# A change to a kernel

A Trainium2 kernel in raw Bass. Each change is traced through the code before it is run; then its result is given, and at the end why.

## The inputs

From the reference program:

~~~python
D_MODEL = 1024
BATCH = 1
SEQ = 512
DEPTH = 2
GRID_W = 64
CTX_LEN = 256
HEAD_DIM = 64
N_HEADS_A = 8
N_KV_A = 2
N_HEADS_B = 8
N_HEADS_C = 8
N_KV_C = 2
MIX_WIDTH = HEAD_DIM * (N_HEADS_A + N_HEADS_B + N_HEADS_C)
Q_BLOCK = 128
NB_ROWS = 8
NB_COLS = 16
WINDOW = 128
ROPE_THETA = 10000.0
EPS = 1e-6
IN_SIZES = (
    N_HEADS_A * HEAD_DIM, N_KV_A * HEAD_DIM, N_KV_A * HEAD_DIM,
    N_HEADS_B * HEAD_DIM, N_HEADS_B * HEAD_DIM, N_HEADS_B * HEAD_DIM,
    N_HEADS_C * HEAD_DIM, N_KV_C * HEAD_DIM, N_KV_C * HEAD_DIM,
    MIX_WIDTH,
)
IN_WIDTH = sum(IN_SIZES)
N_EVEN = (DEPTH + 1) // 2
N_ODD = DEPTH // 2
RNN_WIDTH = D_MODEL // 2
LRU_HEADS = 8
LRU_HEAD_DIM = RNN_WIDTH // LRU_HEADS
LRU_CONV = 4
LRU_C = 8.0
LRU_A_MIN = 0.9
LRU_A_MAX = 0.999
HYENA_WIDTH = D_MODEL // 2
HYENA_ORDER = 2
HYENA_SHORT_CONV = 3
FILTER_EMB = 33
FILTER_HIDDEN = 64
HYENA_DECAY_TARGET = 1e-2
HYENA_FAST_PCT = 0.3
HYENA_SLOW_PCT = 1.5
HYENA_SHIFT = 0.05
CONF_KERNEL = 31
N_MOD = 6
def setup_inputs(seed=0):
    out = dict(first_inputs(seed))
    for name, value in second_inputs(seed + 1).items():
        if name != "x":
            out[name + "_2"] = value
    return out
def setup_inputs(seed=0):
    import zlib
    import numpy as np
    out = dict(_drawn_inputs(seed))
    spreads = {}
    factors = {'q_norm_a': 8.0,
     'k_norm_a': 8.0,
     'rpb_b': 8.0,
     'sink_c': 8.0,
     'conv_a_b_2': 3.457,
     'lru_br_2': 64.0,
     'lru_bi_2': 38.52,
     'conv_b_b_2': 7.634,
     'cf_b1_2': 8.0,
     'cf_dw_b_2': 8.0,
     'cf_ln_g_2': 2.8,
     'cf_ln_b_2': 33.04,
     'cf_b2_2': 24.26,
     'norm2_g_2': 2.72}
    for name, (base, spread) in spreads.items():
        noise = np.random.default_rng([zlib.crc32(name.encode()), seed]).standard_normal(out[name].shape)
        drawn = base * np.exp(spread * noise) if base else spread * noise
        out[name] = __import__('jax').numpy.asarray(drawn.astype(out[name].dtype))
    for name, factor in factors.items():
        out[name] = (out[name] * factor).astype(out[name].dtype)
    return out
~~~

## The kernel

This version passes the check below. Parts that the changes do not touch are left out, as marked.

~~~python
import numpy as np
import concourse.bass as bass
from concourse import mybir
from contextlib import ExitStack
P = 128
D = 1024
KT = D // P
N = 512
NC = 256
NA = N + NC
TT = N // P
DEPTH = 2
HD = 64
GRID_W = 64
ROWS = N // GRID_W
N_EXPERTS = 16
CAP = 2 * N // N_EXPERTS
EPS = 1e-6
RING = 6
# ... lines 20 to 25 stand in the diff
VECTORS = [("norm_w", 16), ("final_norm_w", 8), ("norm1_g", 16), ("norm2_g", 16), ("final_g", 8),
           ("qn", 2), ("kn", 2), ("sink", 16), ("mod_b", 288), ("cvec", 32), ("conv_a_w", 16),
           ("conv_a_b", 4), ("lru_br", 8), ("lru_bi", 8), ("lru_lam", 8), ("conv_b_w", 36),
           ("conv_b_b", 12), ("filt_b1", 1), ("filt_b2", 1), ("filt_f0", 1), ("filt_f1", 1),
           ("filt_bias", 8), ("cf_b1", 16), ("cf_dw_w", (2 * TAPS + 1) * 8), ("cf_dw_b", 8),
           ("cf_ln_g", 8), ("cf_ln_b", 8), ("cf_b2", 8), ("iota", CAP), ("kscale", 4)]
NV = sum(n for _, n in VECTORS)
# ... lines 33 to 39 left out
NK = sum(n for _, n in CONSTS)
# ... lines 41 to 92 left out
def unit_order():
    first = [("ada", 0, u) for u in range(12)]
    mods = {1: [("ada", 1, u) for u in range(12)], 2: [("w_mod", 0, u) for u in range(24)],
            3: [("w_mod", 1, u) for u in range(24)]}
    for layer in range(DEPTH):
        u = 0
        for item in schedule(layer)[1]:
            if item[0] in ("k", "q"):
                first.append(("w_in", layer, u))
                u += 1
# ... lines 103 to 109 stand in the diff
    return first, second
class Count:
    def __init__(self):
        self.big = self.pt = 0
        self.seen = {}
# ... lines 115 to 117 left out
    def next(self, name, k=1):
        self.seen[name] = self.seen.get(name, 0) + k
        return self.value(self.seen[name], self.per.get(name, 0))
    def next_big(self):
        self.big += 1
        return self.big - 1
# ... lines 124 to 126 left out
    def fills(self, k):
        return self.value(k + 1, self.per.get("big", 0))
    def over(self, k):
        return self.value(k // 2 + 1, self.per.get("big", 0) // 2)
# ... lines 131 to 148 left out
def build(nc, A):
    F = mybir.dt.float32
# ... lines 151 to 157 left out
    with ExitStack() as ctx:
# ... lines 159 to 164 left out
        HT = sb("HT", [P, KT, NA])
# ... lines 166 to 171 left out
        RS = sb("RS", [P, NA])
# ... lines 173 to 175 left out
        BIG = [pb(f"BIG{s}", [P, 1024]) for s in range(2)]
# ... lines 177 to 182 left out
        def vec(name, a, n=1):
            return VEC[:, VOFF[name] + a:VOFF[name] + a + n]
# ... lines 185 to 203 left out
        at = Arena()
        U = at(12, NA)
        Q = at(2, NA)
        K = at(2, NA)
# ... lines 208 to 210 left out
        SG = at(2, NA)
        PROB = at(2, NA + 1)
        PTS = at(2, NA)
        RB = at(2, HD)
        BIAS = at(BIAS_SLOTS, 16 * HD)
# ... lines 216 to 240 stand in the diff
        FSMALL = RS[:, 0:640]
        HARG, HRND = const("cos"), const("sin")
        HID = sine_net
        hyena_slots = [(len(first_units) - 4 - len(HYENA_UNITS) + x) % RING for x in range(len(HYENA_UNITS))]
        FILT_W3 = W[:, hyena_slots[0], :]
# ... lines 246 to 248 left out
        HTF = HT[:, :, :].rearrange("p a b -> p (a b)")
        FS, FD, UT = (HTF[:, x * 2048:(x + 1) * 2048].rearrange("p (a b) -> p a b", b=N) for x in range(3))
        at = Arena()
# ... lines 252 to 255 left out
        at = Arena()
# ... lines 257 to 271 left out
        def sem(name):
            return ctx.enter_context(nc.semaphore(name))
# ... lines 274 to 277 left out
        unit_used = sem("unit_used")
        big_filled = sem("big_filled")
        big_free = [sem("big_free0"), sem("big_free1")]
# ... lines 281 to 300 left out
        act_chain = sem("act_chain")
        dve_chain = sem("dve_chain")
        pads_ready = sem("pads_ready")
        xa_ready = sem("xa_ready")
        hy_ready = sem("hy_ready")
        lam_exp = sem("lam_exp")
        decay_ready = sem("decay_ready")
        lru_gates = sem("lru_gates")
# ... lines 309 to 315 stand in the diff
        sin_ready = sem("sin_ready")
        filt_ready = sem("filt_ready")
        spec_ready = sem("spec_ready")
        glu_sig = sem("glu_sig")
        dw_base = sem("dw_base")
# ... lines 321 to 349 left out
        def _(sp):
            sp.dma_start(CONST[:, :], A["consts"]).then_inc(consts_loaded, 16)
            sp.dma_start(VEC[:, :], A["vecs"]).then_inc(consts_loaded, 16)
            def load(n, src):
                if n >= RING:
                    sp.wait_ge(unit_used, n - RING + 1)
                sp.dma_start(W[:, n % RING, :], src).then_inc(unit_loaded[n % RING], 16)
            def stream(base, source, count, start):
                done = start
                rounds = (count - done) // RING
                with sp.Fori(0, rounds) as i:
                    for s in range(RING):
                        n = base + done + s
                        sp.wait_ge(unit_used, i * RING + (n - RING + 1))
# ... lines 364 to 368 left out
            def experts(layer, base):
                srcs = [A[w][layer].rearrange("e (q k p) n -> (e q) p k n", k=2, p=P)
                        for w in ("exp_w1", "exp_w3", "exp_w2")]
                with sp.Fori(0, MOE_PAIRS) as i:
                    for s in range(MOE_UNITS):
                        which, q, expert = s // 8, s % 8 // 2, s % 2
                        n = base + s
                        sp.wait_ge(unit_used, i * MOE_UNITS + (n - RING + 1))
# ... lines 377 to 388 left out
            for k in range(KT):
                sp.wait_ge(out_ready, k + 1)
                sp.dma_start(A["out"][:, k, :], HT[:, k, 0:N]).then_inc(out_stored, 16)
            sp.wait_ge(out_stored, 16 * KT)
        @block.gpsimd
        def _(pool):
# ... lines 395 to 404 left out
            pool.dma_start(FSMALL, A["filt_small"]).then_inc(hyena_loaded, 16)
# ... lines 406 to 409 left out
        def _(pe):
            me = Count()
            unit = {"n": 0, "open": 0}
            def mm(out, lhsT, rhs, start, stop):
                ins = pe.matmul(out, lhsT, rhs, start=start, stop=stop)
                if unit["open"]:
                    assert not (start and stop)
                    ins.then_inc(unit_used, unit["open"])
                    unit["open"] = 0
                return ins
            def next_unit():
                n = unit["n"]
                unit["n"] += 1
                per = 16 * MOE_UNITS // RING
                pe.wait_ge(unit_loaded[n % RING], me.value(16 * (n // RING + 1), per))
                return W[:, n % RING, :]
            def unit_done():
                unit["open"] += 1
# ... lines 428 to 479 left out
            def attention(layer):
# ... lines 481 to 487 left out
                for what, x in order:
# ... lines 489 to 515 left out
                    elif what == "g":
                        project(w, slice(P, 2 * P), HT, nq)
                        unit_done()
# ... lines 519 to 594 left out
                        pe.wait_ge(sums_inverted, me.next("sums_inverted"))
                        pe.matmul(OP[:, P:2 * P], RB.rearrange("p h d -> p (h d)"), const("ident"),
                                  start=True, stop=True).then_inc(o_filled, 1)
                pe.wait_ge(y_ready, y_before[layer] + len(steps) // 2)
                for m in range(KT):
# ... lines 600 to 641 stand in the diff
                pe.wait_ge(sin_ready, me.next("sin_ready"))
                for o in range(2):
                    for t in range(TT):
                        k_use = me.next_big()
                        if k_use >= 2:
                            pe.wait_ge(big_free[k_use % 2], me.over(k_use - 2))
                        for way in range(2):
                            c = (o * 2 + way) * 512
                            ins = pe.matmul(BIG[k_use % 2][:, way * N:way * N + N], HID[0:65, t * P:t * P + P],
                                            FILT_W3[0:65, c:c + 512], start=True, stop=True)
                            if way == 0 and unit["open"]:
                                ins.then_inc(unit_used, unit["open"])
                                unit["open"] = 0
# ... lines 655 to 671 left out
                    if o == 0:
                        pe.wait_ge(hy_ready, 12)
                    else:
                        pe.wait_ge(big_free[conv_use % 2], me.over(conv_use))
                    for half in range(2):
# ... lines 677 to 679 left out
                        for t in range(2):
                            for c in range(4):
                                tok = (2 * half + t) * P
                                last = pe.transpose(BIG[k_use % 2][:, t * N + c * P:t * N + c * P + P],
                                                    HY[:, c, tok:tok + P], const("ident"))
# ... lines 685 to 714 left out
                for _ in HYENA_UNITS:
                    unit_done()
                pe.wait_ge(big_free[conv_use % 2], me.over(conv_use))
                pe.wait_ge(big_free[(conv_use - 1) % 2], me.over(conv_use - 1))
                for u in range(4):
                    w = next_unit().rearrange("p (k n) -> p k n", k=KT)
                    for half in range(2):
# ... lines 722 to 757 left out
            def experts(layer):
# ... lines 759 to 808 left out
                with pe.Fori(0, MOE_PAIRS) as i:
# ... lines 810 to 829 left out
                    for t in range(TT):
                        ins = pe.transpose(PT[:, t * P:t * P + P],
                                           GONEH[:, t, :, :].rearrange("p a b -> p (a b)"), const("ident"))
                        if t == 0:
                            ins.then_inc(unit_used, unit["open"])
# ... lines 835 to 852 left out
                    for m2 in range(4):
# ... lines 854 to 856 left out
                        for half in range(2):
# ... lines 858 to 860 left out
                            if m == 0:
                                last.then_inc(unit_used, unit["open"])
# ... lines 863 to 886 left out
        def _(act):
            me = Count()
            def norm(n, updates, shift):
                for k in range(KT):
                    if updates:
                        act.wait_ge(big_free[updates[k] % 2], me.over(updates[k]))
                    act.activation(HT[:, k, 0:n], XC[:, k, 0:n], ACT.Square).then_inc(squares, 1)
                k_use = me.next_big()
                act.wait_ge(big_filled, me.fills(k_use))
# ... lines 896 to 898 left out
                act.activation(RS[:, 0:n], RS[:, 0:n], ACT.Exp, scale=-0.5).then_inc(rs_ready, 1)
                if shift is None:
                    return
                for k in range(KT):
                    act.wait_ge(h_scaled, me.next("h_scaled"))
                    ins = act.activation(HT[:, k, 0:N], HT[:, k, 0:N], ACT.Identity, bias=shift(k, 0))
                    if n > N:
                        ins = act.activation(HT[:, k, N:n], HT[:, k, N:n], ACT.Identity, bias=shift(k, 1))
                    ins.then_inc(h_ready, 1)
            def attention(layer):
# ... lines 909 to 912 left out
                for what, x in order:
                    if what == "mod_rows":
                        mod_rows()
                    elif what in ("k", "q"):
# ... lines 917 to 921 left out
                        act.wait_ge(big_filled, me.fills(k_use))
                        dst = K[:, kv % 2, 0:n] if what == "k" else Q[:, x % 2, 0:n]
                        scale = HD ** -0.5 if what == "q" and kind != "A" else 1.0
                        act.activation(dst, BIG[k_use % 2][:, 0:n], ACT.Copy, scale=scale)\
                            .then_inc(big_free[k_use % 2], 1)
                        raw = (k_use, dst, n)
# ... lines 928 to 932 left out
                    elif what == "g":
                        k_use = me.next_big()
                        act.wait_ge(big_filled, me.fills(k_use))
                        act.activation(GATE_T[:, 0:nq], BIG[k_use % 2][:, 0:nq], ACT.Tanh, scale=0.5)\
                            .then_inc(gate_tanh, 1)
                    elif what.startswith("norm_"):
                        n = NA if what == "norm_k" else nq
                        k_use = me.next_big()
                        act.wait_ge(big_filled, me.fills(k_use))
                        scale, bias = (1.0 / HD, 0) if what == "norm_k" else (1.0, 1)
                        act.activation(SQT[:, 0:n], BIG[k_use % 2][:, 0:n], ACT.Ln, bias=EPSC[:, bias:bias + 1],
                                       scale=scale).then_inc(big_free[k_use % 2], 1)
                        act.wait_ge(big_free[k_use % 2], me.over(k_use))
                        act.activation(SQT[:, 0:n], SQT[:, 0:n], ACT.Exp, scale=-0.5).then_inc(qk_rs, 1)
# ... lines 947 to 957 left out
                    elif what == "E":
# ... lines 959 to 962 left out
                        act.activation(PROB[:, x % 2, 0:b - a], BIG[k_use % 2][:, a:b], ACT.Exp,
                                       bias=STAT[:, x % 4:x % 4 + 1],
                                       accum_out=STAT[:, 4 + x % 4:5 + x % 4]).then_inc(big_free[k_use % 2], 1)
                    elif what == "T":
# ... lines 967 to 970 left out
                        act.activation(PTS[:, x % 2, 0:w], PT[:, 0:w], ACT.Copy).then_inc(pt_free, 1)
# ... lines 972 to 976 left out
            def mod_rows():
                k_use = me.next_big()
                act.wait_ge(big_filled, me.fills(k_use))
# ... lines 980 to 982 left out
                act.activation(RS[:, :], BIG[k_use % 2][:, 0:NA], ACT.Copy).then_inc(big_free[k_use % 2], 1)
            mod_waits = [False]
            def square(raw):
                k_use, dst, n = raw
                act.wait_ge(big_free[k_use % 2], me.over(k_use))
# ... lines 988 to 993 stand in the diff
                    act.activation(XAR[:, t, 1:1 + N], BIG[k_use % 2][:, 0:N], ACT.Copy)
                    act.activation(CXR[:, t, 1:1 + NC], BIG[k_use % 2][:, N:NA], ACT.Copy)\
                        .then_inc(big_free[k_use % 2], 1)
                for t in range(4):
                    k_use = me.next_big()
# ... lines 999 to 1043 stand in the diff
                        k_use = me.next_big()
                        act.wait_ge(big_filled, me.fills(k_use))
                        for part in range(2):
                            ins = act.activation(KF[:, part * 4 + f, :], BIG[k_use % 2][:, part * N:part * N + N],
                                                 ACT.Copy, scale=vec("kscale", f))
                        ins.then_inc(big_free[k_use % 2], 1)
                    for half in range(2):
                        k_use = me.next_big()
                        act.wait_ge(big_filled, me.fills(k_use))
                        act.activation(UT[:, 2 * half:2 * half + 2, :],
                                       BIG[k_use % 2][:, :].rearrange("p (a b) -> p a b", b=N), ACT.Copy)\
# ... lines 1055 to 1059 left out
            def conformer():
                for j in range(KT):
                    k_use = me.next_big()
                    act.wait_ge(big_filled, me.fills(k_use))
                    act.activation(CSIG[:, j % 2, :], BIG[k_use % 2][:, N:1024], ACT.Sigmoid,
                                   bias=vec("cf_b1", KT + j)).then_inc(glu_sig, 1)
                    act.wait_ge(big_free[k_use % 2], me.over(k_use))
                    act.activation(CY[:, j, :], CU[:, j, :], ACT.Identity, bias=vec("cf_dw_b", j),
                                   scale=vec("cf_dw_w", TAPS * KT + j)).then_inc(dw_base, 1)
                mean_use = me.big
                me.big += 1
                for k in range(KT):
# ... lines 1072 to 1075 left out
                    act.activation(HT[:, k, 0:N], CY[:, k, :], ACT.Square).then_inc(squares, 1)
                k_use = me.next_big()
                act.wait_ge(big_filled, me.fills(k_use))
                act.activation(RS[:, 0:N], BIG[k_use % 2][:, 0:N], ACT.Ln, bias=EPSC[:, 0:1], scale=1.0 / D)\
                    .then_inc(big_free[k_use % 2], 1)
                act.wait_ge(big_free[k_use % 2], me.over(k_use))
                act.activation(RS[:, 0:N], RS[:, 0:N], ACT.Exp, scale=-0.5).then_inc(rs_ready, 1)
                for k in range(KT):
                    act.wait_ge(ln_scaled, me.next("ln_scaled"))
                    act.activation(CU[:, k, :], CY[:, k, :], ACT.Silu, bias=vec("cf_ln_b", k)).then_inc(h_ready, 1)
                uses = list(range(me.big, me.big + KT))
                for k in range(KT):
# ... lines 1088 to 1090 left out
                    act.wait_ge(big_filled, me.fills(k_use))
                    act.activation(CFT[:, k % 2, :], BIG[k_use % 2][:, 0:N], ACT.Identity,
                                   bias=vec("cf_b2", k)).then_inc(cf_add, 1)
                return uses
            def experts(layer):
                act.wait_ge(pt_free, me.pt_over(me.pt))
                act.activation(PROBS, PROBS, ACT.Exp).then_inc(logits_exp, 1)
                for t in range(TT):
                    k_use = me.next_big()
                    act.wait_ge(big_filled, me.fills(k_use))
                    act.activation(HTOK[:, t, :], BIG[k_use % 2][:, :], ACT.Copy).then_inc(big_free[k_use % 2], 1)
                me.pt += 3
                def gathered():
                    k_use = me.next_big()
                    act.wait_ge(big_filled, me.fills(k_use))
                    act.activation(XS.rearrange("p a b -> p (a b)"), BIG[k_use % 2][:, :], ACT.Copy)\
                        .then_inc(big_free[k_use % 2], 1)
                gathered()
                with act.Fori(0, MOE_PAIRS) as i:
# ... lines 1110 to 1112 left out
                    act.wait_ge(big_filled, me.fills(k_use))
# ... lines 1114 to 1118 left out
                    act.activation(HXT.rearrange("p a b -> p (a b)"), PT[:, :], ACT.Copy).then_inc(pt_free, 1)
                    k_use = me.next_big()
                    act.wait_ge(big_filled, me.fills(k_use))
                    act.activation(YK, BIG[k_use % 2][:, :], ACT.Copy).then_inc(big_free[k_use % 2], 1)
# ... lines 1123 to 1126 left out
            act.activation(CCS[:, 0:32], vec("cvec", 0, 32), ACT.Silu).then_inc(cvec_ready, 1)
# ... lines 1128 to 1150 left out
        def _(dve):
            me = Count()
            def link(ins):
                ins.then_inc(dve_chain, 1)
                dve.wait_ge(dve_chain, me.next("dve_chain"))
# ... lines 1156 to 1175 left out
            def add_gated(n, gates):
                for m in range(KT):
                    k_use = me.next_big()
                    dve.wait_ge(big_filled, me.fills(k_use))
# ... lines 1180 to 1184 left out
            def attention(layer):
# ... lines 1186 to 1189 left out
                for what, x in order:
# ... lines 1191 to 1197 left out
                    elif what == "v":
                        k_use = me.next_big()
                        dve.wait_ge(big_filled, me.fills(k_use))
                        dve.tensor_copy(V[:, kv % 2, :, :].rearrange("p a b -> p (a b)"),
                                        BIG[k_use % 2][:, 0:NA]).then_inc(big_free[k_use % 2], 1)
                    elif what == "g":
                        k_use = me.next_big()
                        dve.wait_ge(big_filled, me.fills(k_use))
                        dve.wait_ge(gate_tanh, me.next("gate_tanh"))
                        dve.scalar_tensor_tensor(SG[:, x % 2, 0:nq], GATE_T[:, 0:nq], 1.0,
                                                 BIG[k_use % 2][:, 0:nq], ALU.add, ALU.mult)\
                            .then_inc(big_free[k_use % 2], 1)
                    elif what.startswith("norm_"):
                        me.big += 1
                        dve.wait_ge(qk_rs, me.next("qk_rs"))
                        dst, n, w = (K[:, kv % 2, :], NA, "kn") if what == "norm_k" else (Q[:, x % 2, :], nq, "qn")
                        dve.scalar_tensor_tensor(dst[:, 0:n], dst[:, 0:n], vec(w, layer), SQT[:, 0:n],
                                                 ALU.mult, ALU.mult).then_inc(qk_normed, 1)
                        dve.wait_ge(qk_normed, me.next("qk_normed"))
                    elif what.startswith("rope_"):
                        dst = K[:, kv % 2, 0:N] if what == "rope_k" else Q[:, x % 2, 0:N]
                        k_use = me.next_big()
                        dve.wait_ge(big_filled, me.fills(k_use))
                        dve.tensor_tensor(ROPE_T, BIG[k_use % 2][:, 0:N], const("sin"), ALU.mult)\
                            .then_inc(big_free[k_use % 2], 1)
                        link(dve.tensor_tensor(dst, dst, const("cos"), ALU.mult))
                        dve.wait_ge(big_free[k_use % 2], me.over(k_use))
                        dve.tensor_tensor(dst, dst, ROPE_T, ALU.add).then_inc(qk_roped, 1)
                    elif what == "S":
# ... lines 1227 to 1229 left out
                        dve.wait_ge(big_filled, me.fills(k_use))
                        out = BIG[k_use % 2]
                        if kind == "B" and t < TT:
# ... lines 1233 to 1236 left out
                            ins = dve.tensor_tensor(out[:, 0:N], out[:, 0:N], BIAS[:, head % BIAS_SLOTS, a:a + N], ALU.add)
# ... lines 1238 to 1242 left out
                        if kind == "C":
                            a, b = score_span(kind, t)
                            if t < TT:
                                if t > 0:
                                    link(dve.tensor_tensor(out[:, a:a + P], out[:, a:a + P], const("mprev"), ALU.add))
                                if t < TT - 1:
                                    link(dve.tensor_tensor(out[:, N - P:N], out[:, N - P:N], const("mnext"), ALU.add))
                            head = j + 4 * h
                            link(dve.tensor_copy(out[:, NA:NA + 1], vec("sink", 8 * layer + head)))
# ... lines 1252 to 1272 left out
            def convolve(dst, raw, n, taps, weight, bias):
                link(dve.tensor_scalar(dst, raw[:, 0:n], weight(0), bias, ALU.mult, ALU.add))
                for j in range(1, taps):
                    ins = dve.scalar_tensor_tensor(dst, raw[:, j:j + n], weight(j), dst, ALU.mult, ALU.add)
                    if j < taps - 1:
                        link(ins)
                return ins
            def even_layer():
                for t in range(4):
                    k_use = me.next_big()
                    dve.wait_ge(big_filled, me.fills(k_use))
                    dve.wait_ge(big_free[(me.big - 1) % 2], me.over(me.big - 1))
                    link(convolve(XAC[:, t, :], XAR[:, t, :], N, 4, lambda j: vec("conv_a_w", j * 4 + t),
                                  vec("conv_a_b", t)))
# ... lines 1287 to 1318 stand in the diff
                link(dve.reciprocal(s, q))
                link(dve.tensor_tensor(s, s, e, ALU.mult))
                link(dve.tensor_tensor(s2, s, s, ALU.mult))
                link(dve.tensor_scalar(q, s2, 1.0 / 15, None, ALU.mult))
                for odd in (13, 11, 9, 7, 5, 3):
                    link(dve.scalar_tensor_tensor(q, q, 1.0 / odd, s2, ALU.add, ALU.mult))
                link(dve.scalar_tensor_tensor(q, q, 1.0, s, ALU.add, ALU.mult))
                link(dve.tensor_scalar(s2, vec("lru_lam", 0, 8), -1.0, 0.0, ALU.mult, ALU.max))
# ... lines 1327 to 1356 stand in the diff
                                                         ALU.mult, ALU.add)
                        else:
                            link(dve.tensor_tensor_scan(h[:, NA - 1:N - 1:-1], a[:, NA - 1:N - 1:-1],
# ... lines 1360 to 1370 stand in the diff
                        k_use = me.next_big()
                        dve.wait_ge(big_filled, me.fills(k_use))
                        out = BIG[k_use % 2]
                        fwd, bwd = FS[:, t, :], KF[:, t, :]
                        link(dve.tensor_tensor(fwd, out[:, 0:N], WIN[:, t, :], ALU.mult))
# ... lines 1376 to 1381 left out
                        dve.tensor_tensor(fwd, fwd, bwd, ALU.add).then_inc(filt_ready, 1)
# ... lines 1383 to 1387 left out
                    for f in range(4):
                        k_use = me.next_big()
                        dve.wait_ge(big_filled, me.fills(k_use))
# ... lines 1391 to 1404 left out
                        dve.tensor_tensor(zs, zs, t1, ALU.add).then_inc(spec_ready, 1)
                        dve.wait_ge(spec_ready, me.next("spec_ready"))
                    for c in range(4):
                        k_use = me.next_big()
                        dve.wait_ge(big_filled, me.fills(k_use))
                        u = HY[:, c, :]
                        link(dve.scalar_tensor_tensor(u, u, vec("filt_bias", o * 4 + c), BIG[k_use % 2][:, 0:N],
                                                      ALU.mult, ALU.add))
                        dve.tensor_tensor(u, u, HY[:, 4 * (o + 1) + c, :], ALU.mult)\
                            .then_inc(big_free[k_use % 2], 1)
                add_gated(N, lambda m, c: mod(2, 2, m, c))
            def conformer():
                for j in range(KT):
                    k_use = me.next_big()
                    dve.wait_ge(big_filled, me.fills(k_use))
                    dve.wait_ge(glu_sig, me.next("glu_sig"))
                    dve.scalar_tensor_tensor(CU[:, j, :], BIG[k_use % 2][:, 0:N], vec("cf_b1", j),
                                             CSIG[:, j % 2, :], ALU.add, ALU.mult).then_inc(big_free[k_use % 2], 1)
                    dve.wait_ge(dw_base, me.next("dw_base"))
                    shifts = [s for s in range(-TAPS, TAPS + 1) if s]
                    for s in shifts:
                        lo, hi = max(0, -s) * GRID_W, (ROWS - max(0, s)) * GRID_W
                        ins = dve.scalar_tensor_tensor(CY[:, j, lo:hi], CU[:, j, lo + s * GRID_W:hi + s * GRID_W],
                                                       vec("cf_dw_w", (s + TAPS) * KT + j), CY[:, j, lo:hi],
                                                       ALU.mult, ALU.add)
# ... lines 1430 to 1435 left out
                dve.wait_ge(big_filled, me.fills(k_use))
                for k in range(KT):
                    ins = dve.scalar_tensor_tensor(CY[:, k, :], BIG[k_use % 2][:, 0:N], -1.0 / D, CY[:, k, :],
                                                   ALU.mult, ALU.add)
# ... lines 1440 to 1443 left out
                for k in range(KT):
                    dve.scalar_tensor_tensor(CY[:, k, :], CY[:, k, :], vec("cf_ln_g", k), RS[:, 0:N],
                                             ALU.mult, ALU.mult).then_inc(ln_scaled, 1)
                for m in range(KT):
# ... lines 1448 to 1450 left out
                    dve.scalar_tensor_tensor(XC[:, m, 0:N], CFT[:, m % 2, :], mod(3, 2, m, 0), XC[:, m, 0:N],
                                             ALU.mult, ALU.add).then_inc(big_free[k_use % 2], 1)
            def experts(layer):
# ... lines 1454 to 1479 left out
                dve.tensor_scalar(slot, slot, -1.0, None, ALU.add).then_inc(slots_ready, 1)
# ... lines 1481 to 1494 left out
                with dve.Fori(0, MOE_PAIRS) as i:
# ... lines 1496 to 1504 left out
                    dve.wait_ge(big_filled, me.fills(k_use))
# ... lines 1506 to 1510 left out
                    for m2 in range(4):
                        k_use = me.next_big()
                        dve.wait_ge(big_filled, me.fills(k_use))
# ... lines 1514 to 1529 left out
            norm(N, vec("final_norm_w", 0, 8), None, None, XC, None).then_inc(block_done, 1)
# ... lines 1531 to 1536 left out
            dve.memset(HYR[:, :, N + 1:N + 4], 0.0).then_inc(pads_ready, 1)
# ... lines 1538 to 1550 left out
def constants():
# ... lines 1552 to 1555 left out
    half = HD // 2
# ... lines 1557 to 1595 left out
def lay_out(x):
# ... lines 1597 to 1603 left out
    vec = {
# ... lines 1605 to 1621 left out
        vec[name] = np.zeros((P, 1), f32)
# ... lines 1623 to 1630 left out
    def unit(w):
# ... lines 1632 to 1698 left out
    first, second = unit_order()
# ... lines 1700 to 1734 left out
~~~

## The check

Each version is built for the chip and then run in the instruction-level simulator with its race detector on. The run must end, and the outputs must be finite and agree with the reference within bounds. A version can fail by a data race, a semaphore race, a deadlock, NaN or inf, wrong values, a read of memory that it has not written, or a refusal by the build. The simulator fills memory that was never written with NaN and refuses most reads of bytes that still belong to an earlier tile. The race detector takes semaphore waits and drains, with what follows from them, as order. Queue order serves between TensorE's matmuls and transposes, except in the row-tile case below; on another engine it does not order a compute instruction's write after an earlier compute instruction's read, whatever the distance. It also counts as data races, when nothing orders them, two engines on one PSUM bank and 32-partition quadrant, reads included; two matmuls from different row tiles of one tiling mode into one bank and quadrant; and two Pool instructions in which different Q7 cores both read or both write the same 16 partitions, the cores being counted from each operand's start partition. A wait on an engine's compute instruction covers its earlier compute instructions. Most reads of SBUF or PSUM bytes last written under another tensor's name are refused, padding included.

## Change 1, to the kernel above

~~~diff
--- before.py
+++ after.py
@@ -20,6 +20,7 @@
 UNIT = 2048
 MASKED = -1e30
 PAIRS = [("B", j) for j in range(4)] + [("A", j) for j in range(4)] + [("C", j) for j in range(4)]
+LRU_BEFORE = [0, 3, 5, 8]
 HYENA_UNITS = ["filt_w3", "window", "dft_cos", "dft_sin", "dft_edge"]
 TAPS = ROWS - 1
 NF = N
@@ -103,7 +104,7 @@
             elif item[0] == "mod_rows":
                 first += [mods[item[1]].pop(0) for _ in range(MOD_UNITS)]
         first += [("w_out", layer, m) for m in range(KT)]
-    first += [("w_in_2", 0, u) for u in range(10)] + [("lru", 0, 0)]
+    first += [("w_in_2", 0, u) for u in range(4)] + [("lru", 0, 0)] + [("w_in_2", 0, u) for u in range(4, 10)]
     first += [(table, 0, 0) for table in HYENA_UNITS]
     first += [("w_out_2", 0, u) for u in range(4)]
     second = [("cf_w1", 0, u) for u in range(8)] + [("cf_w2", 0, u) for u in range(4)]
@@ -216,25 +217,21 @@
         ROPE_T = at(N)
         at = Arena()
         HY = at(12, N)
-        YA = at(4, N)
+        XAC = at(4, N)
+        YA = XAC
         lru_start = at.at
         GATE = at(4, N)
-        XAC = at(4, N)
         CXC = at(4, NC)
-        IX = at(8, NA)
-        raw_start = at.at
-        XAR = at(4, N + 4)
-        CXR = at(4, NC + 4)
-        HYR = at(2, N + 4)
-        raw_end = at.at
-        at.at = raw_start
+        LR = at(2, NA)
+        IX = at(2, NA)
         LA = at(2, NA)
         LT = at(NA)
         LH = at(2, NA)
         SPT = at(8, 8)
-        at.at = max(at.at, raw_end)
+        XAR = at(4, N + 4)
+        CXR = at(4, NC + 4)
+        HYR = at(2, N + 4)
         sine_net = at(N)
-        LR = HT[:, :, :]
         at.at = lru_start
         KF = at(8, N)
         ZF = at(8, N)
@@ -309,7 +306,6 @@
         lru_a = sem("lru_a")
         lru_v = sem("lru_v")
         lru_sqrt = sem("lru_sqrt")
-        lru_scanned = sem("lru_scanned")
         lru_done = sem("lru_done")
         hyena_loaded = sem("hyena_loaded")
         sin_arg = sem("sin_arg")
@@ -600,42 +596,46 @@
                     w = next_unit()[:, 0:12 * P].rearrange("p (k n) -> p k n", k=12)
                     project(w, slice(0, P), U, nq, 12)
                     unit_done()
+            def lru_gates_of(t, w):
+                pe.wait_ge(xa_ready, me.next("xa_ready"))
+                for d in range(2):
+                    for g in range(2):
+                        k_use = me.next_big()
+                        pe.wait_ge(big_free[k_use % 2], me.over(k_use - 2))
+                        lhsT = w[:, (g * 2 + d) * 4 + t, :]
+                        out = BIG[k_use % 2]
+                        pe.matmul(out[:, 0:N], lhsT, XAC[:, t, :], start=True, stop=True)
+                        pe.matmul(out[:, N:NA], lhsT, CXC[:, t, :], start=True, stop=True)\
+                            .then_inc(big_filled, 1)
             def even_layer():
+                lru_weights = None
                 for u in range(10):
+                    if u == 4:
+                        lru_weights = next_unit().rearrange("p (g n) -> p g n", n=P)
                     w = next_unit().rearrange("p (k n) -> p k n", k=KT)
                     for half in range(2):
+                        y = 2 * (u - 4) + half
+                        if y in (0, 6):
+                            if y == 0:
+                                pe.wait_ge(hyena_loaded, me.next("hyena_loaded", 16))
+                                lhsT, rhs = FSMALL[0:33, 0:64], FSMALL[0:33, 128:640]
+                            else:
+                                pe.wait_ge(sin_ready, me.next("sin_ready"))
+                                lhsT, rhs = FSMALL[0:64, 64:128], HID[0:64, :]
+                            k_use = me.next_big()
+                            pe.wait_ge(big_free[k_use % 2], me.over(k_use - 2))
+                            pe.matmul(BIG[k_use % 2][0:64, 0:N], lhsT, rhs, start=True, stop=True)\
+                                .then_inc(big_filled, 1)
+                        if y in LRU_BEFORE:
+                            lru_gates_of(LRU_BEFORE.index(y), lru_weights)
                         project(w, slice(half * P, half * P + P), HT, NA if u < 2 else N,
                                 follow=u == 0 and half == 0)
-                    unit_done()
-                    if u == 3:
-                        pe.wait_ge(hyena_loaded, me.next("hyena_loaded", 16))
-                        k_use = me.next_big()
-                        pe.wait_ge(big_free[k_use % 2], me.over(k_use - 2))
-                        pe.matmul(BIG[k_use % 2][0:64, 0:N], FSMALL[0:33, 0:64], FSMALL[0:33, 128:640],
-                                  start=True, stop=True).then_inc(big_filled, 1)
-                    if u == 6:
-                        pe.wait_ge(sin_ready, me.next("sin_ready"))
-                        k_use = me.next_big()
-                        pe.wait_ge(big_free[k_use % 2], me.over(k_use - 2))
-                        pe.matmul(BIG[k_use % 2][0:64, 0:N], FSMALL[0:64, 64:128], HID[0:64, :],
-                                  start=True, stop=True).then_inc(big_filled, 1)
-                w = next_unit().rearrange("p (g n) -> p g n", n=P)
-                pe.wait_ge(xa_ready, me.next("xa_ready", 4))
-                for t in range(4):
-                    for d in range(2):
-                        for g in range(2):
-                            k_use = me.next_big()
-                            if k_use >= 2:
-                                pe.wait_ge(big_free[k_use % 2], me.over(k_use - 2))
-                            lhsT = w[:, (g * 2 + d) * 4 + t, :]
-                            out = BIG[k_use % 2]
-                            ins = pe.matmul(out[:, 0:N], lhsT, XAC[:, t, :], start=True, stop=True)
-                            if unit["open"]:
-                                ins.then_inc(unit_used, unit["open"])
-                                unit["open"] = 0
-                            pe.matmul(out[:, N:NA], lhsT, CXC[:, t, :], start=True, stop=True)\
-                                .then_inc(big_filled, 1)
-                unit_done()
+                    if u != 4 + LRU_BEFORE[-1] // 2:
+                        if u < 4 or u > 4 + LRU_BEFORE[-1] // 2:
+                            unit_done()
+                    else:
+                        for _ in range(u - 2):
+                            unit_done()
                 assert unit["n"] % RING == hyena_slots[0]
                 for _ in HYENA_UNITS:
                     next_unit()
@@ -988,6 +988,9 @@
                 act.activation(SQT[:, 0:n], dst, ACT.Square).then_inc(qk_squared, 1)
             def even_layer():
                 act.wait_ge(pads_ready, me.next("pads_ready"))
+                act.activation(SPT[:, 0, :], vec("lru_lam", 0, 8), ACT.Abs).then_inc(act_chain, 1)
+                act.wait_ge(act_chain, me.next("act_chain"))
+                act.activation(SPT[:, 1, :], SPT[:, 0, :], ACT.Exp, scale=-1.0).then_inc(lam_exp, 1)
                 for t in range(4):
                     k_use = me.next_big()
                     act.wait_ge(big_filled, me.fills(k_use))
@@ -999,45 +1002,44 @@
                     act.wait_ge(big_filled, me.fills(k_use))
                     act.activation(GATE[:, t, :], BIG[k_use % 2][:, 0:N], ACT.Gelu_apprx_tanh)\
                         .then_inc(big_free[k_use % 2], 1)
-                for t in range(12):
-                    if t == 0 or t == 6:
-                        me.big += 1
-                    if t == 4 or t == 10:
-                        act.wait_ge(sin_arg, me.next("sin_arg"))
-                        act.activation(HID[0:64, :], HARG[0:64, :], ACT.Sin).then_inc(sin_ready, 1)
-                    if t >= 2:
-                        act.wait_ge(hy_ready, t - 1)
-                    k_use = me.next_big()
-                    act.wait_ge(big_filled, me.fills(k_use))
-                    act.activation(HYR[:, t % 2, 1:1 + N], BIG[k_use % 2][:, 0:N], ACT.Copy)\
-                        .then_inc(big_free[k_use % 2], 1)
-                act.wait_ge(hy_ready, 12)
-                act.activation(SPT[:, 0, :], vec("lru_lam", 0, 8), ACT.Abs).then_inc(act_chain, 1)
-                act.wait_ge(act_chain, me.next("act_chain"))
-                act.activation(SPT[:, 1, :], SPT[:, 0, :], ACT.Exp, scale=-1.0).then_inc(lam_exp, 1)
-                first = me.big
-                for t in range(4):
+                def lru_gates_and_decay(t):
+                    if t > 0:
+                        act.wait_ge(lru_done, t)
+                    else:
+                        act.wait_ge(decay_ready, me.next("decay_ready"))
                     for d in range(2):
                         for g, (dst, name) in enumerate(((LR, "lru_br"), (IX, "lru_bi"))):
                             k_use = me.next_big()
                             act.wait_ge(big_filled, me.fills(k_use))
-                            act.activation(dst[:, d * 4 + t, :], BIG[k_use % 2][:, 0:NA], ACT.Sigmoid,
+                            act.activation(dst[:, d, :], BIG[k_use % 2][:, 0:NA], ACT.Sigmoid,
                                            bias=vec(name, d * 4 + t)).then_inc(big_free[k_use % 2], 1)
-                act.wait_ge(decay_ready, me.next("decay_ready"))
-                act.wait_ge(big_free[(me.big - 2) % 2], me.over(me.big - 2))
-                for t in range(4):
-                    for d in range(2):
-                        n = 2 * t + d
-                        s = d * 4 + t
-                        if n >= 2:
-                            act.wait_ge(lru_scanned, n - 1)
-                        act.activation(LA[:, n % 2, :], LR[:, s, :], ACT.Exp, scale=SPT[:, 7, s:s + 1])
-                        act.activation(LR[:, s, :], LR[:, s, :], ACT.Tanh, scale=SPT[:, 6, s:s + 1])\
-                            .then_inc(lru_a, 1)
                     for d in range(2):
                         s = d * 4 + t
+                        k_use = me.big - 4 + 2 * d
+                        act.wait_ge(big_free[k_use % 2], me.over(k_use))
+                        act.activation(LA[:, d, :], LR[:, d, :], ACT.Exp, scale=SPT[:, 7, s:s + 1])
+                        act.activation(LR[:, d, :], LR[:, d, :], ACT.Tanh, scale=SPT[:, 6, s:s + 1])\
+                            .then_inc(lru_a, 1)
+                def lru_roots():
+                    for d in range(2):
                         act.wait_ge(lru_v, me.next("lru_v"))
-                        act.activation(LR[:, s, :], LR[:, s, :], ACT.Sqrt).then_inc(lru_sqrt, 1)
+                        act.activation(LR[:, d, :], LR[:, d, :], ACT.Sqrt).then_inc(lru_sqrt, 1)
+                for t in range(12):
+                    if t == 0 or t == 6:
+                        me.big += 1
+                    if t in LRU_BEFORE:
+                        lru_gates_and_decay(LRU_BEFORE.index(t))
+                    if t >= 2:
+                        act.wait_ge(hy_ready, t - 1)
+                    k_use = me.next_big()
+                    act.wait_ge(big_filled, me.fills(k_use))
+                    act.activation(HYR[:, t % 2, 1:1 + N], BIG[k_use % 2][:, 0:N], ACT.Copy)\
+                        .then_inc(big_free[k_use % 2], 1)
+                    if t in LRU_BEFORE:
+                        lru_roots()
+                    if t == 1 or t == 7:
+                        act.wait_ge(sin_arg, me.next("sin_arg"))
+                        act.activation(HID[0:64, :], HARG[0:64, :], ACT.Sin).then_inc(sin_ready, 1)
                 for o in range(2):
                     me.big += TT
                     for f in range(4):
@@ -1287,32 +1289,6 @@
                     convolve(CXC[:, t, :], CXR[:, t, :], NC, 4, lambda j: vec("conv_a_w", j * 4 + t),
                              vec("conv_a_b", t)).then_inc(xa_ready, 1)
                 me.big += 4
-                link(dve.memset(HID[64:65, :], 1.0))
-                def sine_argument(x):
-                    magic = 1.5 * 2.0 ** 23
-                    two_pi = 2 * np.pi
-                    two_pi_hi = float(np.float32(6.28125))
-                    k_use = me.next_big()
-                    dve.wait_ge(big_filled, me.fills(k_use))
-                    arg, rnd = HARG[0:64, :], HRND[0:64, :]
-                    dve.tensor_scalar(arg, BIG[k_use % 2][0:64, 0:N], vec(f"filt_b{x + 1}", 0)[0:64],
-                                      vec(f"filt_f{x}", 0)[0:64], ALU.add, ALU.mult)\
-                        .then_inc(big_free[k_use % 2], 1)
-                    dve.wait_ge(big_free[k_use % 2], me.over(k_use))
-                    link(dve.tensor_scalar(rnd, arg, 1.0 / two_pi, magic, ALU.mult, ALU.add))
-                    link(dve.tensor_scalar(rnd, rnd, -magic, None, ALU.add))
-                    link(dve.scalar_tensor_tensor(arg, rnd, -two_pi_hi, arg, ALU.mult, ALU.add))
-                    link(dve.scalar_tensor_tensor(arg, rnd, -(two_pi - two_pi_hi), arg, ALU.mult, ALU.add))
-                    pi32 = 3.1415925
-                    dve.tensor_scalar(arg, arg, -pi32, pi32, ALU.max, ALU.min).then_inc(sin_arg, 1)
-                for t in range(12):
-                    if t % 6 == 0:
-                        sine_argument(t // 6)
-                    k_use = me.big
-                    me.big += 1
-                    dve.wait_ge(big_free[k_use % 2], me.over(k_use))
-                    convolve(HY[:, t, :], HYR[:, t % 2, :], N, 3, lambda j: vec("conv_b_w", j * 12 + t),
-                             vec("conv_b_b", t)).then_inc(hy_ready, 1)
                 dve.wait_ge(lam_exp, me.next("lam_exp"))
                 e, s, s2, q = (SPT[:, x, :] for x in (1, 2, 3, 4))
                 link(dve.tensor_scalar(q, e, 2.0, None, ALU.add))
@@ -1327,30 +1303,41 @@
                 link(dve.scalar_tensor_tensor(q, q, 2.0, s2, ALU.mult, ALU.add))
                 link(dve.tensor_scalar(SPT[:, 6, :], q, 8.0, None, ALU.mult))
                 dve.tensor_scalar(SPT[:, 7, :], q, -8.0, None, ALU.mult).then_inc(decay_ready, 1)
-                for t in range(4):
+                link(dve.memset(HID[64:65, :], 1.0))
+                def sine_argument(x):
+                    magic = 1.5 * 2.0 ** 23
+                    two_pi = 2 * np.pi
+                    two_pi_hi = float(np.float32(6.28125))
+                    k_use = me.next_big()
+                    dve.wait_ge(big_filled, me.fills(k_use))
+                    arg, rnd = HARG[0:64, :], HRND[0:64, :]
+                    dve.tensor_scalar(arg, BIG[k_use % 2][0:64, 0:N], vec(f"filt_b{x + 1}", 0)[0:64],
+                                      vec(f"filt_f{x}", 0)[0:64], ALU.add, ALU.mult)\
+                        .then_inc(big_free[k_use % 2], 1)
+                    dve.wait_ge(big_free[k_use % 2], me.over(k_use))
+                    link(dve.tensor_scalar(rnd, arg, 1.0 / two_pi, magic, ALU.mult, ALU.add))
+                    link(dve.tensor_scalar(rnd, rnd, -magic, None, ALU.add))
+                    link(dve.scalar_tensor_tensor(arg, rnd, -two_pi_hi, arg, ALU.mult, ALU.add))
+                    link(dve.scalar_tensor_tensor(arg, rnd, -(two_pi - two_pi_hi), arg, ALU.mult, ALU.add))
+                    pi32 = 3.1415925
+                    dve.tensor_scalar(arg, arg, -pi32, pi32, ALU.max, ALU.min).then_inc(sin_arg, 1)
+                def lru_inputs(t):
                     for d in range(2):
                         me.big += 2
-                        s = d * 4 + t
                         dve.wait_ge(big_free[(me.big - 1) % 2], me.over(me.big - 1))
-                        dve.tensor_tensor(IX[:, s, 0:N], IX[:, s, 0:N], XAC[:, t, :], ALU.mult)
-                        link(dve.tensor_tensor(IX[:, s, N:NA], IX[:, s, N:NA], CXC[:, t, :], ALU.mult))
-                for t in range(4):
+                        dve.tensor_tensor(IX[:, d, 0:N], IX[:, d, 0:N], XAC[:, t, :], ALU.mult)
+                        link(dve.tensor_tensor(IX[:, d, N:NA], IX[:, d, N:NA], CXC[:, t, :], ALU.mult))
                     for d in range(2):
-                        n = 2 * t + d
-                        s = d * 4 + t
-                        a = LA[:, n % 2, :]
                         dve.wait_ge(lru_a, me.next("lru_a"))
-                        link(dve.tensor_tensor(LT, a, a, ALU.mult))
-                        dve.scalar_tensor_tensor(LR[:, s, :], LT, 1.0, LR[:, s, :], ALU.add, ALU.mult)\
+                        link(dve.tensor_tensor(LT, LA[:, d, :], LA[:, d, :], ALU.mult))
+                        dve.scalar_tensor_tensor(LR[:, d, :], LT, 1.0, LR[:, d, :], ALU.add, ALU.mult)\
                             .then_inc(lru_v, 1)
                         dve.wait_ge(lru_v, me.next("lru_v"))
+                def lru_scans(t):
                     for d in range(2):
-                        n = 2 * t + d
-                        s = d * 4 + t
-                        a = LA[:, n % 2, :]
+                        a, h = LA[:, d, :], LH[:, d, :]
                         dve.wait_ge(lru_sqrt, me.next("lru_sqrt"))
-                        link(dve.tensor_tensor(LT, LR[:, s, :], IX[:, s, :], ALU.mult))
-                        h = LH[:, d, :]
+                        link(dve.tensor_tensor(LT, LR[:, d, :], IX[:, d, :], ALU.mult))
                         if d == 0:
                             link(dve.tensor_tensor_scan(h[:, N:NA], a[:, N:NA], LT[:, N:NA], 0.0, ALU.mult, ALU.add))
                             ins = dve.tensor_tensor_scan(h[:, 0:N], a[:, 0:N], LT[:, 0:N], h[:, NA - 1:NA],
@@ -1360,11 +1347,22 @@
                                                         LT[:, NA - 1:N - 1:-1], 0.0, ALU.mult, ALU.add))
                             ins = dve.tensor_tensor_scan(h[:, N - 1::-1], a[:, N - 1::-1], LT[:, N - 1::-1],
                                                          h[:, N:N + 1], ALU.mult, ALU.add)
-                        ins.then_inc(lru_scanned, 1)
-                        dve.wait_ge(lru_scanned, me.next("lru_scanned"))
+                        link(ins)
                     link(dve.tensor_tensor(LT[:, 0:N], LH[:, 0, 0:N], LH[:, 1, 0:N], ALU.add))
                     dve.tensor_tensor(YA[:, t, :], LT[:, 0:N], GATE[:, t, :], ALU.mult).then_inc(lru_done, 1)
                     dve.wait_ge(lru_done, me.next("lru_done"))
+                for t in range(12):
+                    if t % 6 == 0:
+                        sine_argument(t // 6)
+                    if t in LRU_BEFORE:
+                        lru_inputs(LRU_BEFORE.index(t))
+                    k_use = me.big
+                    me.big += 1
+                    dve.wait_ge(big_free[k_use % 2], me.over(k_use))
+                    convolve(HY[:, t, :], HYR[:, t % 2, :], N, 3, lambda j: vec("conv_b_w", j * 12 + t),
+                             vec("conv_b_b", t)).then_inc(hy_ready, 1)
+                    if t in LRU_BEFORE:
+                        lru_scans(LRU_BEFORE.index(t))
                 dve.wait_ge(unit_loaded[hyena_slots[1]], 16 * ((len(first_units) - 3 - len(HYENA_UNITS)) // RING + 1))
                 for o in range(2):
                     for t in range(TT):
~~~

### Trace

1. The hunks, in order.
- New constant `LRU_BEFORE = [0, 3, 5, 8]`.
- `unit_order`: the `lru` unit moves from after the ten `w_in_2` units to between units 3 and 4. It touches W ring slots and load order.
- Arena: YA becomes XAC, LR leaves HT for a two-slot buffer, IX shrinks to two slots, and XAR, CXR, HYR no longer overlap LA, LT, LH, SPT. `sine_net` moves.
- Semaphore `lru_scanned` is removed.
- PE: `lru_gates_of(t, w)` runs before half-projections y = 0, 3, 5, 8. The two sine matmuls move to y = 0 and 6. The `unit_done` calls are regrouped.
- ACT: lam exponent first, then gates, decay and roots inside the twelve-trip loop.
- DVE: decay math first, then `lru_inputs` and `lru_scans` inside the twelve-trip loop.

2. Does the load order match PE's consumption? Number the units locally: w_in_2 0..3 are L0..L3, lru is L4, w_in_2 4..8 are L5..L9, w_in_2 9 is L10, the hyena tables are L11..L15. PE calls `next_unit` once for u = 0..3. At u = 4 it first takes `lru_weights` (L4), then `w` (L5). After that u = 5..9 take L6..L10. The orders agree, and the total is still 11, so `assert unit["n"] % RING == hyena_slots[0]` is unaffected.

3. Are the release counts right? u = 0..3 call `unit_done` once each. `4 + LRU_BEFORE[-1] // 2` is 8, so u = 4..7 call nothing. u = 8 calls it `u - 2` = 6 times, for L4..L9. u = 9 calls it once. The total is 4 + 6 + 1 = 11, which is correct as a sum.

4. When does each release reach `unit_used`? `unit_done` does `unit["open"] += 1`; the printed line only marks it pending. The increment is attached by the next `mm`: `ins.then_inc(unit_used, unit["open"])`. The bare `pe.matmul` calls for sine and gates do not carry it. Let B be the global number of L0. The pending release of L3 rides on the first `mm` of the u = 4 projection, after the sine and gate matmuls. From then on `unit_used` is B + 4 and `open` is 0 until the end of u = 8.

5. Are L5..L9 loadable in that span? `load` has `sp.wait_ge(unit_used, n - RING + 1)` with RING = 6.
- L4 needs B - 1 and L5 needs B: the release of L(-1) was sent before u = 0.
- L6 needs B + 1, L7 B + 2, L8 B + 3: sent during u = 1, 2, 3.
- L9 needs B + 4: sent by the first `mm` of u = 4.

All are met. Six units, L4..L9, then occupy all six ring slots at once.

6. What does u = 9 need? L10 goes to the slot of L4, and its load waits `unit_used >= B + 10 - 6 + 1 = B + 5`, one above the present B + 4. At the end of u = 8, `open` becomes 6 with no instruction carrying it. The loop then enters u = 9, whose first action is `w = next_unit()`, which issues `pe.wait_ge(unit_loaded[n % RING], ...)` for L10. The first `mm` that would carry the six releases is in `project`, after that wait. So PE waits for L10's DMA, SP waits for `unit_used` to reach B + 5, and the increment sits behind PE's own wait.

7. Could anything else raise `unit_used` there? The printed increments of it are all PE instructions: `mm`, the filter matmuls with `way == 0`, and the expert transposes and matmuls. At u = 9 these lie later on the same PE queue. The old slot count for the hyena tables differs: there five units are held, so the sixth slot leaves the following unit loadable. Before the change each u released before the next but five load was needed. The lines after `unit["open"] += 1` (428 on) are left out, and no visible line suggests a flush inside `unit_done`: the hand-written flushes elsewhere send exactly `unit["open"]`. The cycle closes.

8. Could a race be met earlier? First PSUM numbering. From y = 0: PE does sine, four gate uses, projection 0. ACT skips one at t = 0, takes four, then the copy. DVE takes one in `sine_argument`, adds 2 twice in `lru_inputs`, then one. At t = 6 all three again count a sine use first. At t = 3, 5, 8 all count four gates before the projection. The banks agree, and PE waits `me.over(k_use - 2)` before each reuse.

9. Is the new LR/IX reuse ordered? For t = 1, ACT waits `lru_done >= 1`, which follows DVE's last read of LR, IX and LA from t = 0. DVE's IX multiply waits for the i gate's `big_free`; `lru_a` covers LA and LR; `lru_v` and `lru_sqrt` alternate the in-place LR steps. After a direction's scans, LT is rewritten in `lru_scans` only after `link(ins)`, which replaces `lru_scanned`. Within ACT, Exp reads LR and Tanh overwrites it with no wait between: the pair is carried over with different indices, and by the check's wording queue order alone would not serve. The old code had the same adjacent pair and is stated to pass, so the change adds no exposure of a new kind there, though this is not a proof of order.

10. Is YA over XAC safe? YA[t] is written in `lru_scans(t)`, after `lru_inputs(t)` read XAC[t] under `link`. PE read XAC[t] before `big_filled`, which ACT waited for before the `big_free` that DVE waited for. CXC is separate. HID's second write at t = 7 follows `sin_arg` 2, which DVE raises only after PE's matmul reading HID filled its bank.

11. Spaces: from `lru_start`, sums are 2048 + 1024 + 1536 × 3 + 768 + 1536 + 64 + 2064 + 1040 + 1032 = 14184 floats, so `sine_net` sits at 14184..14696. KF and ZF take 8192, below it. The former end was 15912 including XAC, measured from the same start, so the arena does not grow there. SPT is written by ACT after `pads_ready`, and the DVE steps on it wait `lam_exp`; ACT's use of slots 6 and 7 waits `decay_ready`.

12. Weighing. The ring cycle at u = 9 depends on no timing: six held slots, a seventh load needed before the release can issue. ACT would then sit at t = 10 on `big_filled`, DVE on ACT's `big_free`. The remaining suspicion, ACT's LR Exp and Tanh pair, is inherited. The forecast is a hang with PE on L10's `unit_loaded` and SP on `unit_used`.

Verdict before the run: it deadlocks (chance of passing: 4 in 100).

### Result

The version deadlocked.

~~~text
DeadlockException: Deadlock detected!
simulate(): machine quiescent with 12 timeline(s) still parked — deadlock:
  Core 0: SP waits for PE, PE waits for SP.
  The program has branches, so an instruction said to be still to come may never run.
  Core 0: SP is stuck at I-14637 (FusedRegOps, just before kernel.py:360): unit_used (Sem109) is 128 and must be >= 129. PE I-7647 (Matmult, kernel.py:410) would add 6, but comes 1 instruction after I-7646, where PE is stuck; 42 more instructions would add to it.
  Core 0: PE is stuck at I-7646 (EventSemaphore, just before kernel.py:410): unit_loaded2 (Sem105) is 352 and must be >= 368. SP I-97 (DMACopy, kernel.py:360) adds 16 on each pass of its loop, and SP is stuck in that loop at I-14637; 9 more instructions would add to it.
  Core 0: DVE is stuck at I-13820 (TensorScalarPtr, kernel.py:1276): big_free0 (Se
~~~

## Trying a fix

Step 6 found this fault. In its terms B is 124: SP sees `unit_used` at B + 4 = 128 and needs 129 for unit 134. PE needs `unit_loaded2` at 368, one instruction before the Matmult adding 6. The DVE line is cut.

~~~diff
--- before.py
+++ after.py
@@ -629,12 +629,11 @@
                         if y in LRU_BEFORE:
                             lru_gates_of(LRU_BEFORE.index(y), lru_weights)
+                            if y == LRU_BEFORE[-1]:
+                                for _ in range(u - 3):
+                                    unit_done()
                         project(w, slice(half * P, half * P + P), HT, NA if u < 2 else N,
                                 follow=u == 0 and half == 0)
-                    if u != 4 + LRU_BEFORE[-1] // 2:
-                        if u < 4 or u > 4 + LRU_BEFORE[-1] // 2:
-                            unit_done()
-                    else:
-                        for _ in range(u - 2):
-                            unit_done()
+                    if u < 4 or u >= 4 + LRU_BEFORE[-1] // 2:
+                        unit_done()
                 assert unit["n"] % RING == hyena_slots[0]
                 for _ in HYENA_UNITS:
~~~

After the last gates, five releases, L4 to L8, ride on the first `mm` of projection y = 8, so `unit_used` reaches 133 before PE waits for L10. L9 stays held and is released by the first `mm` of u = 9; the total remains 4 + 5 + 1 + 1 = 11. No slot is freed before its last reader. The risk is a hidden race in the reordered LRU work, or an overlap with left-out buffers, but the printed waits seem complete. Chance of passing: 87 in 100.

The patched version passed the check.

The pass confirms that the five releases on the first projection matmul of y = 8 break the cycle, and it showed none of the forecast's hidden faults; the patched version was not run on a chip. The patch cures the fault: it adds no wait, keeps L4 held until its last gates, and gives up no part of the change. The patch's two edits, in one hunk, were tested only together.

## Why change 1 failed

The rule comes from the code's own ring waits: the release that a load needs has to ride on an instruction that PE issues before it waits for that load. Before the change `unit_done` followed each of these eleven units in turn, so the next unit's matmuls carried it in time. A chip would hang too (not run): the Trainium skill's page on debugging hangs names unsatisfiable semaphore waits as a cause.

The trace in hindsight. The verdict before the run was right, and step 6 decided it. Step 7 rested on left-out lines after `unit["open"] += 1`; the message settles that nothing there flushed. Its DVE line, stuck on `big_free0`, fits step 12.

Step 9's doubt, ACT's Exp reading LR before Tanh overwrites it, was closed mainly on the earlier code passing. The patched version keeps that pair and passed, so the checker does not object, which settles nothing about the chip.

To carry over. When a change keeps a ring slot in use longer or postpones releases, count the units held against the ring size at each load wait, and, where the consumer's own engine carries the release, check that the instruction carrying it is issued before that engine's wait for the load that needs it.
